# A change to a kernel

A Trainium2 kernel in Tile. Each change is traced through the code before it is run; then its result is given, and at the end why.

## The inputs

From the reference program:

~~~python
D_MODEL = 1024
BATCH = 1
SEQ = 512
DEPTH = 2
N_MIXERS = 2
HEAD_DIM = 128
N_MAIN_HEADS = 12
N_MEM_HEADS = 4
N_MEM = 256
INNER = (N_MAIN_HEADS + N_MEM_HEADS) * HEAD_DIM
MAIN_W = N_MAIN_HEADS * HEAD_DIM
MEM_W = N_MEM_HEADS * HEAD_DIM
RET_KEY_DIM = HEAD_DIM // 2
BLOCK_Q = 128
RET_CHUNK = 128
ROPE_BASE = 10000.0
EPS = 1e-6
NEG = -1e30
FOX_IN = 3 * MAIN_W + N_MAIN_HEADS + MEM_W + INNER
RET_IN = 2 * N_MAIN_HEADS * RET_KEY_DIM + MAIN_W + MEM_W + INNER
N_FOX = len(range(0, DEPTH, N_MIXERS))
N_RET = len(range(1, DEPTH, N_MIXERS))
kernel_name = "fox_retention_interleaved_hybrid"
_drawn_inputs = setup_inputs
def setup_inputs(seed: int = 0) -> dict:
    key = jax.random.key(seed)
    ks = jax.random.split(key, 10)
    f32 = jnp.float32
    x = jax.random.normal(ks[0], (BATCH, SEQ, D_MODEL), f32)
    mem = jax.random.normal(ks[1], (BATCH, N_MEM, D_MODEL), f32)
    norm_g = 1.0 + 0.02 * jax.random.normal(ks[2], (DEPTH, D_MODEL), f32)
    fox_w_in = jax.random.normal(ks[3], (N_FOX, D_MODEL, FOX_IN), f32) * D_MODEL ** -0.5
    fox_b_f = 3.0 + 0.5 * jax.random.normal(ks[4], (N_FOX, N_MAIN_HEADS), f32)
    ret_w_in = jax.random.normal(ks[5], (N_RET, D_MODEL, RET_IN), f32) * D_MODEL ** -0.5
    mem_norm_g = 1.0 + 0.02 * jax.random.normal(ks[6], (D_MODEL,), f32)
    w_mem_kv = jax.random.normal(ks[7], (DEPTH, D_MODEL, 2 * MEM_W), f32) * D_MODEL ** -0.5
    w_out = jax.random.normal(ks[8], (DEPTH, INNER, D_MODEL), f32) * INNER ** -0.5
    final_norm_g = 1.0 + 0.02 * jax.random.normal(ks[9], (D_MODEL,), f32)
    return {"x": x, "mem": mem, "norm_g": norm_g, "fox_w_in": fox_w_in, "fox_b_f": fox_b_f,
            "ret_w_in": ret_w_in, "mem_norm_g": mem_norm_g, "w_mem_kv": w_mem_kv,
            "w_out": w_out, "final_norm_g": final_norm_g}
def setup_inputs(seed=0):
    import zlib
    import numpy as np
    out = dict(_drawn_inputs(seed))
    spreads = {}
    factors = {'norm_g': 2.703, 'mem_norm_g': 8.0, 'final_norm_g': 2.846}
    for name, (base, spread) in spreads.items():
        noise = np.random.default_rng([zlib.crc32(name.encode()), seed]).standard_normal(out[name].shape)
        drawn = base * np.exp(spread * noise) if base else spread * noise
        out[name] = __import__('jax').numpy.asarray(drawn.astype(out[name].dtype))
    for name, factor in factors.items():
        out[name] = (out[name] * factor).astype(out[name].dtype)
    return out
~~~

## The kernel

This version passes the check below. Parts that the changes do not touch are left out, as marked.

~~~python
from contextlib import ExitStack, contextmanager
import math
import concourse.bass as bass
import concourse.tile as tile
from concourse import mybir
from concourse._compat import with_exitstack
F32 = mybir.dt.float32
F32R = mybir.dt.float32r
I32 = mybir.dt.int32
AF = mybir.ActivationFunctionType
ALU = mybir.AluOpType
PSUM = bass.MemoryType.PSUM
DRAM = bass.MemoryType.DRAM
D = 1024
S = 512
NMEM = 256
EPS = 1e-6
NEG_SCALE = -1.0 / math.sqrt(128.0)
BIG = 1e30
BUFS = dict(raw=4, w=4, qk=10, sqs=2, vv=7, gg=8, sz=2, pT=1, dd=5, p=2, cbc=2, km=6, acc=3, s=2, at=3)
TAGS = dict(acc="acc", s="s", t="at", o="at")
MANUAL = ("PE",)
TLS = False
PRIO = (-1, 0, -1, 4)
PBASE = 1000
SPAN5 = 17
SPAN5F = 16
WARM = 13
MAXK = 1.4
WT = 1088
@with_exitstack
def tile_hybrid(ctx, tc, x_in, mem_in, memT_in, g_cols, norm_g, fin_g, b_f, wv0, wp, index, consts, cosT, sinT, dec, out):
    nc = tc.nc
    P = 128
    KD = D // P
    NT = S // P
    cst = ctx.enter_context(tc.tile_pool(name="cst", bufs=1))
    xp = ctx.enter_context(tc.tile_pool(name="xp", bufs=1))
    wpool = ctx.enter_context(tc.tile_pool(name="wpool", bufs=BUFS["w"]))
    work = ctx.enter_context(tc.tile_pool(name="work", bufs=2))
    small = ctx.enter_context(tc.tile_pool(name="small", bufs=4))
    dram = ctx.enter_context(tc.tile_pool(name="dram", bufs=1, space=DRAM))
    psum = ctx.enter_context(tc.tile_pool(name="psum", bufs=1, space=PSUM))
    def ps_at(kind, shape, dt, name):
        tag = TAGS[kind]
        return psum.tile(shape, dt, name=name, tag=tag, bufs=BUFS[tag])
    V, A, G, PE = nc.vector, nc.scalar, nc.gpsimd, nc.tensor
    def mm_group(ps, terms):
        n = len(terms)
        for i, (l, r) in enumerate(terms):
            PE.matmul(ps, lhsT=l, rhs=r, start=(i == 0), stop=(i == n - 1))
    def split3(lh, ll, rh, rl):
        return [(lh, rh), (lh, rl), (ll, rh)]
# ... lines 54 to 56 left out
    def due(chunk):
        saved = tc.cur_priority
        tc.cur_priority = PBASE + int(chunk * 100)
        yield
        tc.cur_priority = saved
    def tile_(tag, shape, dt=F32):
        return work.tile(shape, dt, name=tag, bufs=BUFS[tag])
    csb = cst.tile([P, P], F32, name="csb")
    gc = cst.tile([P, KD], F32, name="gc")
    rbm = cst.tile([P, NMEM], F32, name="rbm")
    ident = csb[:, 0:P]
    nhalf = cst.tile([P, 1], F32, name="nhalf")
    G.memset(nhalf, -0.5)
    eps_t = cst.tile([P, 1], F32, name="eps_t")
    G.memset(eps_t, EPS)
    xt = [xp.tile([P, D], F32, name=f"x{t}") for t in range(NT)]
    hH = xp.tile([P, KD, S], F32R, name="hH")
    hL = xp.tile([P, KD, S], F32R, name="hL")
    km_d = [dram.tile([P, 2, NMEM], F32, name=f"kmd{h}") for h in range(4)]
    vm_d = [dram.tile([P, 2, 512], F32, name=f"vmd{i}") for i in range(2)]
    c_d = dram.tile([12, S], F32, name="c_d")
    st = {}
    def load(ap, tag="vv"):
        t = tile_(tag, [P, D])
        nc.sync.dma_start(out=t, in_=ap)
        return t
    def load_g(ap):
        return load(ap.partition_broadcast(P))
    order = []
    raws, pieces = {}, {}
    nload, nprep = [0], [0]
    def is_v0(key):
        return key[:3] == (0, "v", 0)
    def load_piece():
        i = nload[0]
        if i < len(order):
            key = order[i]
            raw = wpool.tile([P, WT], F32, name="raw", bufs=BUFS["raw"])
            if is_v0(key):
                nc.sync.dma_start(out=raw[:, :1072], in_=wv0[index[key]])
            else:
                nc.sync.dma_start(out=raw[:, :1024], in_=wp[index[key]])
            raws[key] = raw
            nload[0] += 1
    def prep_piece(between=()):
        i = nprep[0]
        if i < len(order):
            key = order[i]
            n = 1072 if is_v0(key) else 1024
            raw = raws.pop(key)
            H = wpool.tile([P, WT], F32R, name="wH", bufs=BUFS["w"])
            L = wpool.tile([P, WT], F32R, name="wL", bufs=BUFS["w"])
            if i == 0:
                V.tensor_copy(out=H[:, :512], in_=raw[:, :512])
                A.copy(out=H[:, 512:n], in_=raw[:, 512:n])
                for f in between:
                    f()
            else:
                A.copy(out=H[:, :n], in_=raw[:, :n])
            V.tensor_tensor(out=L[:, :n], in0=raw[:, :n], in1=H[:, :n].bitcast(F32), op=ALU.subtract)
            pieces[key] = (H, L)
            nprep[0] += 1
            load_piece()
    def retire(*keys):
        for k in keys:
            pieces.pop(k)
            with due(first_use.get(order[min(nprep[0], len(order) - 1)], 0) + PRIO[2]):
                prep_piece()
    retired = []
    def flush_retired():
        retire(*retired)
        retired.clear()
    def split_to(dH, dL, src, scale=None):
        if scale is None:
            A.copy(out=dH, in_=src)
            V.tensor_tensor(out=dL, in0=src, in1=dH.bitcast(F32), op=ALU.subtract)
        else:
            A.activation(dH, src, AF.Copy, scale=scale)
            V.scalar_tensor_tensor(out=dL, in0=src, scalar=scale, in1=dH.bitcast(F32), op0=ALU.mult, op1=ALU.subtract)
    def split_new(tag, src, scale=None):
        H, L = tile_(tag, [P, 512], F32R), tile_(tag, [P, 512], F32R)
        split_to(H, L, src, scale)
        return H, L
    def acc_tile():
        return ps_at("acc", [P, 512], F32, name="acc")
    def rstd_of(src, junk, name):
        ss = small.tile([P, 1], F32, name="ss")
        r = small.tile([P, 1], F32, name="rstd")
        r2 = small.tile([P, 1], F32, name=name, bufs=1)
        A.activation(junk, src, AF.Square, accum_out=ss)
        G.tensor_scalar(out=r, in0=ss, scalar1=1.0 / D, scalar2=EPS, op0=ALU.mult, op1=ALU.add)
        G.tensor_tensor(out=r2, in0=r, in1=nhalf, op=ALU.pow)
        return r2
    def spread(rs, dst):
        pb = ps_at("t", [P, 4, P], F32, name="pt")
        for i, r in enumerate(rs):
            PE.matmul(pb[:, i, :], lhsT=r.to_broadcast([P, P]), rhs=ident, start=True, stop=True)
        n = len(rs)
        A.copy(out=dst[:, :n * P], in_=pb[:, :n, :].rearrange("p n c -> p (n c)"))
    def normed(src, g, dst):
        ss = small.tile([P, 1], F32, name="ss")
        r = small.tile([P, 1], F32, name="rstd")
        r2 = small.tile([P, 1], F32, name="rstd2")
        junk = tile_("vv", [P, D]) if dst is src else dst
        A.activation(junk, src, AF.Square, accum_out=ss)
        G.tensor_scalar(out=r, in0=ss, scalar1=1.0 / D, scalar2=EPS, op0=ALU.mult, op1=ALU.add)
        G.tensor_tensor(out=r2, in0=r, in1=nhalf, op=ALU.pow)
        V.scalar_tensor_tensor(out=dst, in0=src, scalar=r2, in1=g, op0=ALU.mult, op1=ALU.mult)
    def transposes(xn, dests):
        for hf in range(2):
            pt = ps_at("t", [P, 4, P], F32, name="pt")
            for k in range(4):
                c = (hf * 4 + k) * P
                PE.transpose(pt[:, k, :], xn[:, c:c + P], ident)
            for dH, dL, ks in dests(hf):
                split_to(dH, dL, pt[:, ks, :])
    def norm_gen(t, g_key):
        xn = tile_("vv", [P, D])
        normed(xt[t], st[g_key], xn)
        yield
        transposes(xn, lambda hf: [(hH[:, hf * 4:hf * 4 + 4, t * P:(t + 1) * P],
                                    hL[:, hf * 4:hf * 4 + 4, t * P:(t + 1) * P], slice(0, 4))])
        yield
    def f_T(key, done):
        box = {}
        def part(i):
            H, L = pieces[key]
            if i == 0:
                box["ps"] = acc_tile()
            n = 0
            for a, b in ((H, hH), (H, hL), (L, hH)):
                for k in range(KD):
                    if n // 12 == i:
                        PE.matmul(box["ps"], lhsT=a[:, k * P:(k + 1) * P], rhs=b[:, k, :], start=(n == 0), stop=(n == 23))
                    n += 1
            if i == 1:
                done(box["ps"])
                retire(key)
        return [([key], lambda: part(0)), ([], lambda: part(1))]
    def f_q(l, kind, h, scale):
        def done(ps):
            st[l, kind, h] = split_new("qk", ps, scale)
        return f_T((l, kind, h), done)
    def f_z(l, h):
        def done(ps):
            sz = tile_("sz", [P, 512])
            A.activation(sz, ps, AF.Tanh, scale=0.5)
            V.scalar_tensor_tensor(out=sz, in0=sz, scalar=1.0, in1=ps, op0=ALU.add, op1=ALU.mult)
            st[l, "z", h] = sz
        return f_T((l, "z", h), done)
    def f_rot(l, kind, pr):
        def done(ps):
            r, sw = tile_("dd", [P, 512]), tile_("dd", [P, 512])
# ... lines 210 to 213 left out
            with due(now[0] + PRIO[3]):
# ... lines 215 to 217 left out
                for u in range(2):
                    a, b = slice(u * 64, u * 64 + 64), slice(64 - u * 64, 128 - u * 64)
                    H = tile_("qk", [P, 512], F32R)
# ... lines 221 to 224 left out
                    else:
                        L = tile_("qk", [P, 512], F32R)
# ... lines 227 to 231 left out
    def f_v(l, pr):
        keys = [(l, "v", pr, i) for i in range(2)]
        first = l == 0 and pr == 0
        n = 268 if first else 256
        per = 1 if first else 2
        box = {}
        def part(t):
            if t == 0:
                st[l, "v", pr] = [tile_("vv", [P, 4, 256], F32R) for _ in range(2)]
                if first:
                    st["fl"] = small.tile([P, NT, 12], F32, name="fl", bufs=1)
            vH, vL = st[l, "v", pr]
            if t % per == 0:
                box["ps"] = acc_tile()
            ps, u = box["ps"], t % per
            terms = []
            for i, key in enumerate(keys):
                H, L = pieces[key]
                for k4 in range(4):
                    k = i * 4 + k4
                    terms += split3(hH[:, k, t * P:(t + 1) * P], hL[:, k, t * P:(t + 1) * P],
                                    H[:, k4 * n:(k4 + 1) * n], L[:, k4 * n:(k4 + 1) * n])
            mm_group(ps[:, u * 256:u * 256 + n], terms)
            if u == per - 1:
                src = ps[:, :per * 256].rearrange("p (u c) -> p u c", u=per)
                split_to(vH[:, t + 1 - per:t + 1, :], vL[:, t + 1 - per:t + 1, :], src)
                if first:
                    V.tensor_tensor(out=st["fl"][:, t, :], in0=ps[:, 256:268], in1=bfb, op=ALU.add)
            if t == NT - 1:
                retire(*keys)
        return [(keys if t == 0 else [], lambda t=t: part(t)) for t in range(NT)]
    def f_v2(l, prs):
        keys = [(l, "v2", prs[0], i) for i in range(4)]
        box = {}
        def part(t, hf):
            if (t, hf) == (0, 0):
                for pr in prs:
                    st[l, "v", pr] = [tile_("vv", [P, 4, 256], F32R) for _ in range(2)]
            if hf == 0:
                box["ps"] = acc_tile()
            ps = box["ps"]
            ts = slice(t * P, (t + 1) * P)
            for i in (2 * hf, 2 * hf + 1):
                H, L = pieces[keys[i]]
                for k2 in range(2):
                    k, c = 2 * i + k2, slice(k2 * 512, (k2 + 1) * 512)
                    for n, (a, b) in enumerate(split3(hH[:, k, ts], hL[:, k, ts], H[:, c], L[:, c])):
                        PE.matmul(ps, lhsT=a, rhs=b, start=(k == 0 and n == 0), stop=(k == KD - 1 and n == 2))
                if t == NT - 1:
                    retire(keys[i])
            if hf:
                for u, pr in enumerate(prs):
                    vH, vL = st[l, "v", pr]
                    split_to(vH[:, t, :], vL[:, t, :], ps[:, u * 256:(u + 1) * 256])
        return [(keys[2 * hf:2 * hf + 2] if t == 0 else [], lambda t=t, hf=hf: part(t, hf)) for t in range(NT) for hf in range(2)]
    def out_terms(l, pc, heads, t, c0=0, c1=512):
        H, L = pc
        terms = []
        for k2, h in enumerate(heads):
            gH, gL = st[l, "g", h]
            c = slice(k2 * 512 + c0, k2 * 512 + c1)
            terms += split3(gH[:, t * P:(t + 1) * P], gL[:, t * P:(t + 1) * P], H[:, c], L[:, c])
        return terms
    def add_x(ps, t, c0, c1):
        dst = xt[t][:, c0:c1]
        V.tensor_tensor(out=dst, in0=ps, in1=dst, op=ALU.add)
    def out_block(l, pcs, heads, t, hf):
        ps = acc_tile()
        mm_group(ps, sum([out_terms(l, pc, heads[2 * i:2 * i + 2], t) for i, pc in enumerate(pcs)], []))
        add_x(ps, t, hf * 512, hf * 512 + 512)
    def f_out(l, pairs):
# ... lines 303 to 308 left out
                def fn(t=t, hf=hf, keys=keys):
                    for t2 in range(t, t + step):
                        out_block(l, [pieces[k] for k in keys], heads, t2, hf)
                    if t + step == NT:
                        retire(*keys)
                res.append((keys if t == 0 else [], fn))
        return res
    def f_out_last(l, prs, after, fine=False):
        keys = [(l, "o", pr, hf) for hf in range(2) for pr in prs]
        blocks = [(t, c, c + 512) for t in range(NT) for c in (0, 512)]
# ... lines 319 to 322 left out
        def terms(t, c0, c1):
            o = c0 // 512
            return sum([out_terms(l, pieces[l, "o", pr, o], (pr * 2, pr * 2 + 1), t, c0 - o * 512, c1 - o * 512) for pr in prs], [])
        def begin(blk):
            ps = acc_tile()[:, :blk[2] - blk[1]]
            for i, (a, b) in enumerate(terms(*blk)[:early]):
                PE.matmul(ps, lhsT=a, rhs=b, start=(i == 0), stop=False)
            opened[blk] = ps
        def finish(blk):
            ps = opened.pop(blk)
            for i, (a, b) in enumerate(terms(*blk)[early:]):
                PE.matmul(ps, lhsT=a, rhs=b, start=False, stop=(i == 2))
            add_x(ps, *blk)
            after(*blk)
        def fn(t):
            if t == 0:
                for b in ((blocks[0], blocks[2], blocks[1]) if len(prs) > 1 else blocks[:3]):
                    begin(b)
                flush_tail()
            for blk in blocks:
                if blk[0] == t:
                    if blk not in opened:
                        begin(blk)
                    finish(blk)
            if t == NT - 1:
                retired.extend(keys)
        return [(keys if t == 0 else [], lambda t=t: fn(t)) for t in range(NT)]
    def f_km(l, h):
        key = (l, "km", h)
        def fn():
            H, L = pieces[key]
            mT = st["mT"]
            ps = acc_tile()
            terms = []
            for w, c in ((H, 0), (H, 1), (L, 0)):
                for k in range(KD):
                    terms.append((w[:, k * P:(k + 1) * P], mT[k][c]))
            mm_group(ps[:, :NMEM], terms)
            kt = tile_("km" if l == 0 else "qk", [P, 2, NMEM], F32R)
            kn = tile_("dd", [P, 512])
            V.tensor_tensor(out=kn[:, :NMEM], in0=ps[:, :NMEM], in1=rbm, op=ALU.mult)
            split_to(kt[:, 0, :], kt[:, 1, :], kn[:, :NMEM])
            st[l, "km", h] = kt
            retire(key)
        return [([key], fn)]
    def f_vm(l, plan, first=False):
        box = {}
        seen = {}
        def part(steps, final):
            mT = st["mT"]
            if first and steps[0][0] == 0:
                H, L = pieces[l, "vm", 0]
                for _, b in steps:
                    box[b] = acc_tile()
                for w, halves in ((H, (0, 1)), (L, (0,))):
                    for _, b in steps:
                        for k2 in range(2):
                            for c in halves:
                                PE.matmul(box[b], lhsT=mT[k2][c][:, b * P:(b + 1) * P], rhs=w[:, k2 * 512:(k2 + 1) * 512],
                                          start=(w is H and k2 == 0 and c == 0), stop=False)
                retire((l, "vm", 0))
                steps = []
            for i, b in steps:
                H, L = pieces[l, "vm", i]
                if b not in box:
                    box[b] = acc_tile()
                n = 0
                for k2 in range(2):
                    k = 2 * i + k2
                    for a, w in split3(mT[k][0][:, b * P:(b + 1) * P], mT[k][1][:, b * P:(b + 1) * P],
                                       H[:, k2 * 512:(k2 + 1) * 512], L[:, k2 * 512:(k2 + 1) * 512]):
                        PE.matmul(box[b], lhsT=a, rhs=w, start=(i == 0 and n == 0), stop=(i == 3 and n == 5))
                        n += 1
                seen[i] = seen.get(i, 0) + 1
                if seen[i] == 2:
                    retire((l, "vm", i))
            if final:
                if l == 1:
                    vm = [t[:, :1024].rearrange("p (b c) -> p b c", b=2) for t in pt_tiles()]
                else:
                    vm = [tile_("vv", [P, 2, 512], F32R) for _ in range(2)]
                for b in range(2):
                    split_to(vm[0][:, b, :], vm[1][:, b, :], box[b], st["mr"][b])
                st[l, "vm"] = vm
        res, used = [], set()
        for steps in plan:
            keys = [(l, "vm", i) for i, _ in steps if i not in used]
            keys = list(dict.fromkeys(keys))
            used.update(i for i, _ in steps)
            res.append((keys, lambda steps=steps, f=steps is plan[-1]: part(steps, f)))
        return res
    def spill():
        for h in range(4):
            nc.sync.dma_start(out=km_d[h], in_=st[1, "km", h].bitcast(F32))
        for c in range(2):
            nc.sync.dma_start(out=vm_d[c], in_=st[1, "vm"][c].bitcast(F32))
    def km_load():
        for h in range(4):
            kt = tile_("km", [P, 2, NMEM], F32R)
            G.dma_start(out=kt, in_=km_d[h])
            st[1, "km", h] = kt
        for nm, ap in (("cos", cosT), ("sin", sinT)):
            st[nm] = tile_("km", [P, 512])
            nc.sync.dma_start(out=st[nm], in_=ap)
    def vm_load():
        vm = [tile_("vv", [P, 2, 512], F32R) for _ in range(2)]
        for c in range(2):
            G.dma_start(out=vm[c], in_=vm_d[c])
        st[1, "vm"] = vm
    def gate(l, h, o_ps):
        sz = st[l, "z", h]
        V.scalar_tensor_tensor(out=sz, in0=o_ps, scalar=0.5, in1=sz, op0=ALU.mult, op1=ALU.mult)
        st[l, "g", h] = split_new("gg", sz)
    def pt_tiles():
        return [work.tile([P, 1664], F32R, name=n, bufs=BUFS["pT"]) for n in ("pTH", "pTL")]
    def g_mem(l, h):
        qH, qL = st[l, "qm", h]
        km = st[l, "km", h]
        vH, vL = st[l, "vm"]
        ps = {}
        def score(ii):
# ... lines 444 to 447 left out
            nm = small.tile([P, 2], F32, name="nm")
            V.tensor_reduce(out=nm, in_=s, op=ALU.min, axis=mybir.AxisListType.X)
            p = tile_("p", [P, 2, 256])
            sm = small.tile([P, 2], F32, name="sm")
            for u in range(2):
                A.activation(p[:, u, :], s[:, u, :], AF.Exp, bias=nm[:, u:u + 1], scale=-1.0, accum_out=sm[:, u:u + 1])
            rs = small.tile([P, 2], F32, name="rs")
# ... lines 455 to 458 left out
        def trans(ii):
            p = ps[ii]
            pt = ps_at("t", [P, 2, 2, P], F32, name="pt")
            for u in range(2):
                for m in range(2):
                    PE.transpose(pt[:, m, u, :], p[:, u, m * P:(m + 1) * P], ident)
            c = slice(ii * 256, (ii + 1) * 256)
            split_to(pHv[:, :, c], pLv[:, :, c], pt.rearrange("p m u c -> p m (u c)"))
# ... lines 467 to 485 left out
    PTB = [0, 384, 768, 1152]
    def pv(o, v, u, pH, pL, js):
        vH, vL = v
        for j in js:
            c = slice(PTB[j] + j * P, PTB[j] + S)
            for i, (a, b) in enumerate(split3(vH[:, j, u * P:(u + 1) * P], vL[:, j, u * P:(u + 1) * P], pH[:, c], pL[:, c])):
                PE.matmul(o[:, j * P:], lhsT=a, rhs=b, start=(j == 0 and i == 0), stop=(j == NT - 1 and i == 2))
    def g_fox(l, h):
        pr, u = h // 2, h % 2
        ctm = st["ctm"]
        ps = {}
        cbc = tile_("cbc", [P, 512])
        nc.sync.dma_start(out=cbc, in_=c_d[h:h + 1, :].broadcast_to([P, S]))
        def score(i):
# ... lines 500 to 502 left out
            dd = tile_("dd", [P, 512])
# ... lines 504 to 508 left out
            nm = small.tile([P, 1], F32, name="nm")
# ... lines 510 to 512 left out
            sm = small.tile([P, 1], F32, name="sm")
            A.activation(p[:, :n], dd[:, :n], AF.Exp, bias=nm, scale=-1.0, accum_out=sm)
            rs = small.tile([P, 1], F32, name="rs")
# ... lines 516 to 518 left out
        def trans(i):
            p = ps[i]
            pt = ps_at("t", [P, 4, P], F32, name="pt")
            for j in range(i + 1):
                PE.transpose(pt[:, j, :], p[:, j * P:(j + 1) * P], ident)
            c0 = min(i, 1) * P
            view = [T[:, c0:c0 + 1536].rearrange("p (j r) -> p j r", r=384)[:, :i + 1, i * P - c0:(i + 1) * P - c0]
                    for T in (pH, pL)]
            split_to(view[0], view[1], pt[:, :i + 1, :])
# ... lines 528 to 552 left out
        def score(j):
            qH, qL = st[l, "q", h]
            k = st[l, "k", h][:, j * P:(j + 1) * P]
            n = S - j * P
            s = ps_at("s", [P, 512], F32, name="s")
            mm_group(s[:, :n], [(k, qH[:, j * P:]), (k, qL[:, j * P:])])
            p = tile_("p", [P, 512])
            V.tensor_tensor(out=p[:, :n], in0=s[:, :n], in1=dtab[:, :n], op=ALU.mult)
            c = slice(PTB[j] + j * P, PTB[j] + S)
            split_to(pH[:, c], pL[:, c], p[:, :n])
# ... lines 563 to 570 left out
        sq = tile_("p", [P, 512])
# ... lines 572 to 585 left out
        mm_group(sb, [(ones, x) for x in parts])
        y, t = tile_("dd", [P, 512]), tile_("dd", [P, 512])
        A.activation(y, sb, AF.Abs_reciprocal_sqrt, bias=eps_t, scale=1.0 / 128)
        A.activation(t, y, AF.Square)
        V.scalar_tensor_tensor(out=t, in0=sb, scalar=128 * EPS, in1=t, op0=ALU.add, op1=ALU.mult)
# ... lines 591 to 594 left out
        V.scalar_tensor_tensor(out=sz, in0=o, scalar=-0.25 / 128, in1=sz, op0=ALU.mult, op1=ALU.mult)
        V.tensor_tensor(out=sz, in0=sz, in1=y, op=ALU.mult)
# ... lines 597 to 600 left out
    def g_forget():
        def sm(name, dt=F32):
            return small.tile([P, NT, 12], dt, name=name, bufs=1)
        fl = st["fl"]
        ab, e, d, s2, lf = sm("ab"), sm("fe"), sm("fd"), sm("fs2"), sm("lf")
        V.tensor_scalar(out=ab, in0=fl, scalar1=-1.0, scalar2=None, op0=ALU.mult)
        V.tensor_tensor(out=ab, in0=ab, in1=fl, op=ALU.max)
        A.activation(e, ab, AF.Exp, scale=-1.0)
        V.tensor_scalar(out=d, in0=e, scalar1=2.0, scalar2=None, op0=ALU.add)
        V.reciprocal(out=d, in_=d)
        V.tensor_tensor(out=d, in0=d, in1=e, op=ALU.mult)
        V.tensor_tensor(out=s2, in0=d, in1=d, op=ALU.mult)
        V.tensor_scalar(out=e, in0=s2, scalar1=1.0 / 17, scalar2=None, op0=ALU.mult)
        for c in (15, 13, 11, 9, 7, 5, 3):
            V.scalar_tensor_tensor(out=e, in0=e, scalar=1.0 / c, in1=s2, op0=ALU.add, op1=ALU.mult)
        V.scalar_tensor_tensor(out=e, in0=e, scalar=1.0, in1=d, op0=ALU.add, op1=ALU.mult)
        V.tensor_scalar(out=fl, in0=fl, scalar1=0.0, scalar2=None, op0=ALU.min)
        V.scalar_tensor_tensor(out=lf, in0=e, scalar=-2.0, in1=fl, op0=ALU.mult, op1=ALU.add)
# ... lines 619 to 621 left out
        ps = ps_at("t", [P, NT, 12], F32, name="pt")
# ... lines 623 to 628 left out
        V.tensor_copy(out=ctm, in_=ps)
        st["ctm"] = ctm
        yield
        pc = ps_at("t", [P, NT, P], F32, name="pt")
        for t in range(NT):
            PE.transpose(pc[:12, t, :], ctm[:, t, :], ident)
        cT = tile_("dd", [P, 512])
        A.copy(out=cT[:12, :], in_=pc[:12].rearrange("p t c -> p (t c)"))
        nc.sync.dma_start(out=c_d, in_=cT[:12, :])
        yield
    OFF = dict(
        mem=(0, 1, 2, 3, 5, 6),
        fox=(0, 1, 2, 3, 4, 5, 7, 8),
        ret=(0, 1, 2, 3, 5, 6, 8, 9),
        retn=(0, 1, 2, 3, 5, 6, 8.8, 9.8),
        ret2=(0, 1, 2, 3, 5, 6, 8.8, 12),
        forget=(0, 2, 3),
        norm=(0, 2),
        memr=(0, 2.4),
        xload=(0, 1, 2, 3, 4),
    )
    GEN = dict(mem=g_mem, fox=g_fox, ret=g_ret, retn=g_ret, ret2=g_ret, forget=g_forget, norm=norm_gen, memr=lambda: memr_gen(), xload=lambda: xload_gen())
    cycles = []
    tail_jobs = []
    def flush_tail():
        for f in tail_jobs:
            f()
        tail_jobs.clear()
    def cycle(fillers, jobs=(), start=None, mode=None, last=False):
        cycles.append((fillers, jobs, start, mode, last))
    def attn_jobs(kind, l, heads, gap, base=0.0):
        return [(kind, (l, h), base + i * gap) for i, h in enumerate(heads)]
    def start_mem():
        nc.scalar.dma_start(out=gc, in_=g_cols)
        src = [tile_("vv", [P, 4, NMEM]) for _ in range(2)]
        rows = [tile_("vv", [P, D]) for _ in range(2)]
        nc.sync.dma_start(out=src[0], in_=memT_in[0])
        load_piece()
        nc.sync.dma_start(out=src[1], in_=memT_in[1])
        for _ in range(BUFS["raw"] - 1):
            load_piece()
        nc.sync.dma_start(out=csb, in_=consts[:, 0:P])
        for b in range(2):
            nc.sync.dma_start(out=rows[b], in_=mem_in[b * P:(b + 1) * P, :])
        st["msrc"], st["mrows"] = src, rows
        mT = [[tile_("gg", [P, 2, NMEM], F32R) for _ in range(2)] for _ in range(4)]
        st["mTt"] = mT
        st["mT"] = [(m[0][:, k, :], m[1][:, k, :]) for m in mT for k in range(2)]
    def mem_split(k):
        dH, dL = st["mT"][k]
        split_to(dH, dL, st["msrc"][k // 4][:, k % 4, :], gc[:, k:k + 1])
    def first_splits():
        ends = []
        for k in range(2):
            (dH, dL), src, g = st["mT"][k], st["msrc"][0][:, k, :], gc[:, k:k + 1]
            A.activation(dH, src, AF.Copy, scale=g)
            ends.append(lambda dH=dH, dL=dL, src=src, g=g: V.scalar_tensor_tensor(
                out=dL, in0=src, scalar=g, in1=dH.bitcast(F32), op0=ALU.mult, op1=ALU.subtract))
        prep_piece(ends)
    def memr_gen():
        st["mr"] = [rstd_of(st["mrows"][b], st["mrows"][b], f"mr{b}") for b in range(2)]
        yield
        spread(st["mr"], rbm)
        yield
    def xload_gen():
        st["g", 0] = load_g(norm_g[0])
        yield
        for t in range(NT):
            nc.sync.dma_start(out=xt[t], in_=x_in[t * P:(t + 1) * P, :])
            yield
    def build_layer(l):
        late = []
        M = "fox" if l == 0 else "ret"
        fq = (lambda pr: f_q(0, "q", pr * 2, NEG_SCALE) + f_q(0, "k", pr * 2, None) +
              f_q(0, "q", pr * 2 + 1, NEG_SCALE) + f_q(0, "k", pr * 2 + 1, None)) if l == 0 else (
              lambda pr: f_rot(1, "q", pr) + f_rot(1, "k", pr))
        qm = [f_q(l, "qm", h, NEG_SCALE) for h in range(4)]
        cycle(f_v(l, 0) + qm[0] + qm[1], start=("lead", l))
        f0 = fq(0)
        cycle(f_z(l, 12) + f_z(l, 13) + qm[2] + qm[3] + (f0[:2] if l else []),
              attn_jobs("mem", l, (0, 1), 4) + ([] if l else [("forget", (), 0)]), start=("mem", l))
        cycle((f0[2:] if l else []) + f_z(l, 14) + f_z(l, 15) + ([] if l else f0), attn_jobs("mem", l, (2, 3), 4),
              mode=6 if l else None)
        v2 = {pr: f_v2(l, (pr, pr + 1)) for pr in (1, 3)}
        for pr in range(6):
            f = v2[pr][4:] if pr in v2 else []
            z0, z1 = f_z(l, pr * 2), f_z(l, pr * 2 + 1)
            nq = fq(pr + 1) if pr < 5 else []
            if pr == 0:
                f = f + z0 + z1 + nq[:-2] + f_out(l, (6, 7)) + nq[-2:] + v2[1][:4]
            elif pr in (2, 4):
                o = f_out(l, (pr - 2, pr - 1))
                if pr == 2:
                    f = f + z0 + z1 + nq[:-2] + o + nq[-2:] + v2[3][:4]
                elif l == 0:
                    f = f + z0 + z1 + nq[:4] + o[:4] + nq[4:] + o[4:]
                else:
                    f, late = z0 + z1 + nq + o[:4], o[4:]
            elif pr == 5:
                f = f_v(l, 5) + (z0 + z1 + f_out(l, (4,)) if l == 0 else z0 + late + z1)
            elif l == 0:
                f = f + z0 + z1 + nq
            else:
                f = f + nq + z0 + z1
            heads = (pr * 2, pr * 2 + 1)
            if l == 0:
                cycle(f, attn_jobs("fox", l, heads, 6), mode=SPAN5F if pr == 5 else None, last=pr == 5)
            else:
                base = 4 if pr == 0 else 0
                cycle(f, attn_jobs("ret2" if pr in (1, 3) else "retn" if pr < 5 else "ret", l, heads, 7, base),
                      mode=SPAN5 if pr == 5 else 14 + base, last=pr == 5)
    cycle(f_vm(1, [[(i, 0), (i, 1)] for i in range(4)], first=True) +
          sum([f_km(1, h) for h in range(4)], []), [("memr", (), 1.5), ("xload", (), 0.5)], mode=8)
    cycle(sum([f_km(0, h) for h in range(4)], []) + f_vm(0, [[(i, 0), (i, 1)] for i in range(4)]),
          [("norm", (t, ("g", 0)), 2.0 * t) for t in range(NT)], start="x", mode=9)
    build_layer(0)
    cycle(f_out_last(0, (5,), lambda *a: None), [("norm", (t, ("g", 1)), t + 0.5) for t in range(NT)],
          start="l1", mode=4)
    build_layer(1)
    fin = {}
    def after1(t, c0, c1):
        last = t == NT - 1
        rows = slice(t * P, (t + 1) * P)
        src, g = xt[t][:, c0:c1], st["g", 2]
        if c0 == 0:
            fin[t] = tile_("vv", [P, D])
        y = fin[t]
        def one(name):
            return small.tile([P, 1], F32, name=name, bufs=4)
        junk = tile_("dd", [P, 512])[:, :c1 - c0]
        if last and c0 > 0:
            r = one("rstdf")
# ... lines 761 to 775 left out
        A.activation(junk, src, AF.Square, scale=1.0 / 32, accum_out=ss)
# ... lines 777 to 779 left out
        G.tensor_tensor(out=r, in0=ss, in1=fin[t, "r"] if c0 else eps_t, op=ALU.add)
# ... lines 781 to 785 left out
        r2 = one("rstd2")
        G.tensor_tensor(out=r2, in0=r, in1=nhalf, op=ALU.pow)
        def scale():
            V.scalar_tensor_tensor(out=y, in0=xt[t], scalar=r2, in1=g, op0=ALU.mult, op1=ALU.mult)
            nc.sync.dma_start(out=out[rows, :], in_=y)
# ... lines 791 to 794 left out
        for keys, _ in fillers:
# ... lines 796 to 798 left out
    def emit():
# ... lines 800 to 802 left out
        warm = tile_("dd", [P, 512], F32R)
        V.memset(warm.bitcast(F32), 0.0)
        A.activation(small.tile([P, 1], F32, name="ss"), eps_t, AF.Copy, scale=1.0)
        wps = acc_tile()
        for i in range(WARM):
            PE.matmul(wps, lhsT=warm[:, :P], rhs=warm, start=(i == 0), stop=(i == WARM - 1))
        with tc.manual_schedule(engines={mybir.EngineType.DVE, mybir.EngineType.Pool, mybir.EngineType.Activation}):
            for i in range(4):
# ... lines 811 to 815 left out
                    first_splits()
        carry = []
        for ci, (fillers, jobs, start, mode, last) in enumerate(cycles):
            if start == ("lead", 0):
                spill()
                lead.close()
                tro = tile_("dd", [P, 2 * P])
                tc.keep_in_program_order(nc.sync.dma_start(out=tro, in_=consts[:, P:3 * P]))
                tc.keep_in_program_order(A.copy(out=tri, in_=tro[:, :P]))
                tc.keep_in_program_order(A.copy(out=ones, in_=tro[:, P:]))
                nc.sync.dma_start(out=bfb, in_=b_f.partition_broadcast(P))
            elif start == "l1":
                st["g", 1] = load_g(norm_g[1])
            elif start == "end":
                st["g", 2] = load_g(fin_g)
                end.enter_context(tc.manual_schedule(engines={mybir.EngineType.DVE, mybir.EngineType.Pool, mybir.EngineType.Activation}))
            elif start == ("lead", 1):
                km_load()
            elif start == ("mem", 1):
                vm_load()
            nF = len(fillers)
            ev = []
            for kind, args, base in jobs:
                box = {}
                def step(kind=kind, args=args, box=box):
                    if "g" not in box:
                        box["g"] = GEN[kind](*args)
                    with due(now[0] + PRIO[0]):
                        next(box["g"])
# ... lines 845 to 850 left out
            if start == "l1":
                ev.append([nF + 1.2, flush_retired])
            ev = sorted(carry + ev, key=lambda e: e[0])
            for c in range(nF):
                with due(now[0] + PRIO[1]):
                    fillers[c][1]()
                now[0] += 1
                while ev and ev[0][0] < c + 1:
                    ev.pop(0)[1]()
            carry = []
            if last:
                tail_jobs.extend(e[1] for e in ev[-1:])
                for e in ev[:-1]:
                    e[1]()
            else:
                carry = [[p - nF, f] for p, f in ev]
    end = ExitStack()
    tri = cst.tile([P, P], F32R, name="tri")
    ones = cst.tile([P, P], F32R, name="ones")
    bfb = cst.tile([P, 12], F32, name="bfb")
    engines = {"PE": mybir.EngineType.PE, "ACT": mybir.EngineType.Activation, "DVE": mybir.EngineType.DVE,
               "POOL": mybir.EngineType.Pool}
    with tc.manual_schedule(engines={engines[e] for e in MANUAL}):
        emit()
        end.close()
def _tcols(w, c):
    return w[:, c:c + 128].reshape(8, 128, 128).transpose(1, 0, 2).reshape(128, 1024)
def _vcols(w, cols, kper):
    import numpy as np
    a = np.concatenate([w[:, c0:c1] for c0, c1 in cols], axis=1)
    n = a.shape[1]
    a = a.reshape(8 // kper, kper, 128, n).transpose(0, 2, 1, 3)
    return [x.reshape(128, kper * n) for x in a]
def _orows(w, pr, hf):
    return _cat([w[h * 128:(h + 1) * 128, hf * 512:(hf + 1) * 512] for h in (pr * 2, pr * 2 + 1)])
def _cat(xs):
    import numpy as np
    return np.concatenate(xs, axis=1)
def kernel(x, mem, norm_g, fox_w_in, fox_b_f, ret_w_in, mem_norm_g, w_mem_kv, w_out, final_norm_g):
# ... lines 890 to 894 left out
    pcs, index = [], {}
    def add(a, *key):
        index[key] = len(pcs)
        pcs.append(a)
    wv0 = _vcols(fw, [(3072, 3328), (4608, 4620)], 4)
    for l, w, q0, k0, v0, m0, z0 in ((0, fw, 0, 1536, 3072, 4620, 5132), (1, rw, 0, 768, 1536, 3072, 3584)):
# ... lines 901 to 920 left out
        for pr in range(8):
            for hf in range(2):
                add(_orows(wo[l], pr, hf), l, "o", pr, hf)
    wp = np.stack(pcs)
    pos = np.arange(512, dtype=np.float32)
    inv = (1.0 / (np.float32(10000.0) ** (np.arange(32, dtype=np.float32) / np.float32(32)))).astype(np.float32)
    ang = (inv[:, None] * pos[None, :]).astype(np.float32)
    cos, sin = np.cos(ang), np.sin(ang)
    cosT = np.concatenate([cos] * 4, axis=0).astype(np.float32)
    sinT = np.concatenate([-sin, sin] * 2, axis=0).astype(np.float32)
    lg = np.log1p(-np.exp2(-5.0 - np.arange(12, dtype=np.float64)))
    diff = np.arange(512)[None, :] - np.arange(128)[:, None]
    dec = np.where(diff[None] >= 0, 0.125 * np.exp(lg[:, None, None] * np.maximum(diff, 0)[None]), 0.0).astype(np.float32)
    idx = np.arange(128)
    consts = np.concatenate([np.eye(128), (idx[:, None] <= idx[None, :]).astype(np.float64), np.ones((128, 128))],
                            axis=1).astype(np.float32)
    xs, ms = np.asarray(x)[0], np.asarray(mem)[0]
    memT = ms.T.reshape(2, 4, 128, 256).transpose(0, 2, 1, 3)
    gcols = np.asarray(mem_norm_g).reshape(8, 128).T
    ins = [("x", xs), ("mem", ms), ("memT", memT), ("gcols", gcols), ("norm_g", np.asarray(norm_g)),
           ("final_norm_g", np.asarray(final_norm_g)),
           ("fox_b_f", np.asarray(fox_b_f)[0]), ("wv0", np.stack(wv0)), ("wp", wp),
           ("consts", consts), ("cosT", cosT), ("sinT", sinT), ("dec", dec)]
    nc = bacc.Bacc("TRN2", target_bir_lowering=False, num_devices=1, dynamic_dma_scratch_size=4096)
    arrays, aps = {}, []
    for name, a in ins:
        a = np.ascontiguousarray(a)
        arrays[f"in_{name}_dram"] = a
        aps.append(nc.dram_tensor(f"in_{name}_dram", a.shape, mybir.dt.from_np(a.dtype), kind="ExternalInput").ap())
    o = nc.dram_tensor("out_0_dram", (512, 1024), F32, kind="ExternalOutput").ap()
    xa, ma, mta, gca, ng, fg, bf, v0, wpa, ca, ct, st, de = aps
    with tile.TileContext(nc, schedule_with_timeline_sim=TLS) as tc:
        tile_hybrid(tc, xa, ma, mta, gca, ng, fg, bf, v0, wpa, index, ca, ct, st, de, o)
    r = run_bass_kernel_spmd(nc, [arrays], core_ids=[0])
    return r.results[0]["out_0_dram"][None]
~~~

## The check

Each version is built for the chip and then run in the instruction-level simulator with its race detector on. The run must end, and the outputs must be finite and agree with the reference within bounds. A version can fail by a data race, a semaphore race, a deadlock, NaN or inf, wrong values, a read of memory that it has not written, or a refusal by the build. The simulator fills memory that was never written with NaN and refuses most reads of bytes that still belong to an earlier tile. Tile gives a tile its slot at its first write; tiles of one tag take their slots in the order in which the code first writes them, while other ready work may be reordered; a deadlock over slots is found when the kernel is built. The race detector takes semaphore waits and drains, with what follows from them, as order. Queue order serves between TensorE's matmuls and transposes, except in the row-tile case below; on another engine it does not order a compute instruction's write after an earlier compute instruction's read, whatever the distance. It also counts as data races, when nothing orders them, two engines on one PSUM bank and 32-partition quadrant, reads included; two matmuls from different row tiles of one tiling mode into one bank and quadrant; and two Pool instructions in which different Q7 cores both read or both write the same 16 partitions, the cores being counted from each operand's start partition. A wait on an engine's compute instruction covers its earlier compute instructions. Most reads of SBUF or PSUM bytes last written under another tensor's name are refused, padding included.

## Change 1, to the kernel above

~~~diff
--- before.py
+++ after.py
@@ -29,7 +29,7 @@
 MAXK = 1.4
 WT = 1088
 @with_exitstack
-def tile_hybrid(ctx, tc, x_in, mem_in, memT_in, g_cols, norm_g, fin_g, b_f, wv0, wp, index, consts, cosT, sinT, dec, out):
+def tile_hybrid(ctx, tc, x_in, memT_in, g_cols, norm_g, fin_g, b_f, wv0, wp, index, consts, cosT, sinT, dec, out):
     nc = tc.nc
     P = 128
     KD = D // P
@@ -65,6 +65,7 @@
     gc = cst.tile([P, KD], F32, name="gc")
     rbm = cst.tile([P, NMEM], F32, name="rbm")
     ident = csb[:, 0:P]
+    ones = cst.tile([P, P], F32R, name="ones")
     nhalf = cst.tile([P, 1], F32, name="nhalf")
     G.memset(nhalf, -0.5)
     eps_t = cst.tile([P, 1], F32, name="eps_t")
@@ -94,6 +95,9 @@
             raw = wpool.tile([P, WT], F32, name="raw", bufs=BUFS["raw"])
             if is_v0(key):
                 nc.sync.dma_start(out=raw[:, :1072], in_=wv0[index[key]])
+            elif i == 0:
+                for c in (0, 512):
+                    nc.sync.dma_start(out=raw[:, c:c + 512], in_=wp[index[key], :, c:c + 512])
             else:
                 nc.sync.dma_start(out=raw[:, :1024], in_=wp[index[key]])
             raws[key] = raw
@@ -370,17 +374,19 @@
         seen = {}
         def part(steps, final):
             mT = st["mT"]
-            if first and steps[0][0] == 0:
-                H, L = pieces[l, "vm", 0]
-                for _, b in steps:
-                    box[b] = acc_tile()
+            if first and steps[0][0] < 2:
+                i = steps[0][0]
+                H, L = pieces[l, "vm", i]
+                if i == 0:
+                    for _, b in steps:
+                        box[b] = ps_at("s", [P, 512], F32, name="s")
                 for w, halves in ((H, (0, 1)), (L, (0,))):
-                    for _, b in steps:
-                        for k2 in range(2):
+                    for k2 in range(2):
+                        for _, b in steps:
                             for c in halves:
-                                PE.matmul(box[b], lhsT=mT[k2][c][:, b * P:(b + 1) * P], rhs=w[:, k2 * 512:(k2 + 1) * 512],
-                                          start=(w is H and k2 == 0 and c == 0), stop=False)
-                retire((l, "vm", 0))
+                                PE.matmul(box[b], lhsT=mT[2 * i + k2][c][:, b * P:(b + 1) * P], rhs=w[:, k2 * 512:(k2 + 1) * 512],
+                                          start=(i == 0 and w is H and k2 == 0 and c == 0), stop=False)
+                retire((l, "vm", i))
                 steps = []
             for i, b in steps:
                 H, L = pieces[l, "vm", i]
@@ -397,13 +403,18 @@
                 if seen[i] == 2:
                     retire((l, "vm", i))
             if final:
-                if l == 1:
-                    vm = [t[:, :1024].rearrange("p (b c) -> p b c", b=2) for t in pt_tiles()]
+                def finish():
+                    if l == 1:
+                        vm = [t[:, :1024].rearrange("p (b c) -> p b c", b=2) for t in pt_tiles()]
+                    else:
+                        vm = [tile_("vv", [P, 2, 512], F32R) for _ in range(2)]
+                    for b in range(2):
+                        split_to(vm[0][:, b, :], vm[1][:, b, :], box[b], st["mr"][b])
+                    st[l, "vm"] = vm
+                if first:
+                    st["vmfin"] = finish
                 else:
-                    vm = [tile_("vv", [P, 2, 512], F32R) for _ in range(2)]
-                for b in range(2):
-                    split_to(vm[0][:, b, :], vm[1][:, b, :], box[b], st["mr"][b])
-                st[l, "vm"] = vm
+                    finish()
         res, used = [], set()
         for steps in plan:
             keys = [(l, "vm", i) for i, _ in steps if i not in used]
@@ -644,7 +655,7 @@
         ret2=(0, 1, 2, 3, 5, 6, 8.8, 12),
         forget=(0, 2, 3),
         norm=(0, 2),
-        memr=(0, 2.4),
+        memr=(0, 2.6, 3.6),
         xload=(0, 1, 2, 3, 4),
     )
     GEN = dict(mem=g_mem, fox=g_fox, ret=g_ret, retn=g_ret, ret2=g_ret, forget=g_forget, norm=norm_gen, memr=lambda: memr_gen(), xload=lambda: xload_gen())
@@ -661,16 +672,17 @@
     def start_mem():
         nc.scalar.dma_start(out=gc, in_=g_cols)
         src = [tile_("vv", [P, 4, NMEM]) for _ in range(2)]
-        rows = [tile_("vv", [P, D]) for _ in range(2)]
-        nc.sync.dma_start(out=src[0], in_=memT_in[0])
+        nc.sync.dma_start(out=src[0][:, :2, :], in_=memT_in[0, :, :2, :])
+        load_piece()
+        nc.sync.dma_start(out=src[0][:, 2:, :], in_=memT_in[0, :, 2:, :])
         load_piece()
         nc.sync.dma_start(out=src[1], in_=memT_in[1])
-        for _ in range(BUFS["raw"] - 1):
+        nc.sync.dma_start(out=csb, in_=consts[:, 0:P])
+        st["ones"] = tile_("dd", [P, P])
+        nc.sync.dma_start(out=st["ones"], in_=consts[:, 2 * P:3 * P])
+        for _ in range(BUFS["raw"] - 2):
             load_piece()
-        nc.sync.dma_start(out=csb, in_=consts[:, 0:P])
-        for b in range(2):
-            nc.sync.dma_start(out=rows[b], in_=mem_in[b * P:(b + 1) * P, :])
-        st["msrc"], st["mrows"] = src, rows
+        st["msrc"] = src
         mT = [[tile_("gg", [P, 2, NMEM], F32R) for _ in range(2)] for _ in range(4)]
         st["mTt"] = mT
         st["mT"] = [(m[0][:, k, :], m[1][:, k, :]) for m in mT for k in range(2)]
@@ -686,7 +698,28 @@
                 out=dL, in0=src, scalar=g, in1=dH.bitcast(F32), op0=ALU.mult, op1=ALU.subtract))
         prep_piece(ends)
     def memr_gen():
-        st["mr"] = [rstd_of(st["mrows"][b], st["mrows"][b], f"mr{b}") for b in range(2)]
+        A.copy(out=ones, in_=st["ones"])
+        sq = [tile_("vv", [P, 4, NMEM]) for _ in range(2)]
+        for i in range(2):
+            A.activation(sq[i], st["msrc"][i], AF.Square)
+        G.tensor_tensor(out=sq[0], in0=sq[0], in1=sq[1], op=ALU.add)
+        G.tensor_tensor(out=sq[0][:, :2, :], in0=sq[0][:, :2, :], in1=sq[0][:, 2:, :], op=ALU.add)
+        G.tensor_tensor(out=sq[0][:, 0, :], in0=sq[0][:, 0, :], in1=sq[0][:, 1, :], op=ALU.add)
+        sh = tile_("dd", [P, 2, NMEM], F32R)
+        split_to(sh[:, 0, :], sh[:, 1, :], sq[0][:, 0, :])
+        yield
+        pb = ps_at("t", [P, 2, 16], F32, name="pt")
+        ss2 = small.tile([P, 2, 1], F32, name="ss2", bufs=1)
+        st["mr"] = []
+        for b in range(2):
+            mm_group(pb[:, b, :], [(sh[:, c, b * P:(b + 1) * P], ones[:, :16]) for c in range(2)])
+        A.copy(out=ss2, in_=pb[:, :, 0:1])
+        for b in range(2):
+            r, r2 = small.tile([P, 1], F32, name="rstd"), small.tile([P, 1], F32, name=f"mr{b}", bufs=1)
+            G.tensor_scalar(out=r, in0=ss2[:, b, :], scalar1=1.0 / D, scalar2=EPS, op0=ALU.mult, op1=ALU.add)
+            G.tensor_tensor(out=r2, in0=r, in1=nhalf, op=ALU.pow)
+            st["mr"].append(r2)
+        st["vmfin"]()
         yield
         spread(st["mr"], rbm)
         yield
@@ -738,7 +771,7 @@
                 cycle(f, attn_jobs("ret2" if pr in (1, 3) else "retn" if pr < 5 else "ret", l, heads, 7, base),
                       mode=SPAN5 if pr == 5 else 14 + base, last=pr == 5)
     cycle(f_vm(1, [[(i, 0), (i, 1)] for i in range(4)], first=True) +
-          sum([f_km(1, h) for h in range(4)], []), [("memr", (), 1.5), ("xload", (), 0.5)], mode=8)
+          sum([f_km(1, h) for h in range(4)], []), [("memr", (), 1.2), ("xload", (), 0.5)], mode=8)
     cycle(sum([f_km(0, h) for h in range(4)], []) + f_vm(0, [[(i, 0), (i, 1)] for i in range(4)]),
           [("norm", (t, ("g", 0)), 2.0 * t) for t in range(NT)], start="x", mode=9)
     build_layer(0)
@@ -819,10 +852,9 @@
             if start == ("lead", 0):
                 spill()
                 lead.close()
-                tro = tile_("dd", [P, 2 * P])
-                tc.keep_in_program_order(nc.sync.dma_start(out=tro, in_=consts[:, P:3 * P]))
-                tc.keep_in_program_order(A.copy(out=tri, in_=tro[:, :P]))
-                tc.keep_in_program_order(A.copy(out=ones, in_=tro[:, P:]))
+                tro = tile_("dd", [P, P])
+                tc.keep_in_program_order(nc.sync.dma_start(out=tro, in_=consts[:, P:2 * P]))
+                tc.keep_in_program_order(A.copy(out=tri, in_=tro))
                 nc.sync.dma_start(out=bfb, in_=b_f.partition_broadcast(P))
             elif start == "l1":
                 st["g", 1] = load_g(norm_g[1])
@@ -866,7 +898,6 @@
                 carry = [[p - nF, f] for p, f in ev]
     end = ExitStack()
     tri = cst.tile([P, P], F32R, name="tri")
-    ones = cst.tile([P, P], F32R, name="ones")
     bfb = cst.tile([P, 12], F32, name="bfb")
     engines = {"PE": mybir.EngineType.PE, "ACT": mybir.EngineType.Activation, "DVE": mybir.EngineType.DVE,
                "POOL": mybir.EngineType.Pool}
@@ -937,7 +968,7 @@
     xs, ms = np.asarray(x)[0], np.asarray(mem)[0]
     memT = ms.T.reshape(2, 4, 128, 256).transpose(0, 2, 1, 3)
     gcols = np.asarray(mem_norm_g).reshape(8, 128).T
-    ins = [("x", xs), ("mem", ms), ("memT", memT), ("gcols", gcols), ("norm_g", np.asarray(norm_g)),
+    ins = [("x", xs), ("memT", memT), ("gcols", gcols), ("norm_g", np.asarray(norm_g)),
            ("final_norm_g", np.asarray(final_norm_g)),
            ("fox_b_f", np.asarray(fox_b_f)[0]), ("wv0", np.stack(wv0)), ("wp", wp),
            ("consts", consts), ("cosT", cosT), ("sinT", sinT), ("dec", dec)]
@@ -948,8 +979,8 @@
         arrays[f"in_{name}_dram"] = a
         aps.append(nc.dram_tensor(f"in_{name}_dram", a.shape, mybir.dt.from_np(a.dtype), kind="ExternalInput").ap())
     o = nc.dram_tensor("out_0_dram", (512, 1024), F32, kind="ExternalOutput").ap()
-    xa, ma, mta, gca, ng, fg, bf, v0, wpa, ca, ct, st, de = aps
+    xa, mta, gca, ng, fg, bf, v0, wpa, ca, ct, st, de = aps
     with tile.TileContext(nc, schedule_with_timeline_sim=TLS) as tc:
-        tile_hybrid(tc, xa, ma, mta, gca, ng, fg, bf, v0, wpa, index, ca, ct, st, de, o)
+        tile_hybrid(tc, xa, mta, gca, ng, fg, bf, v0, wpa, index, ca, ct, st, de, o)
     r = run_bass_kernel_spmd(nc, [arrays], core_ids=[0])
     return r.results[0]["out_0_dram"][None]
~~~

### Trace

1. Hunks in order.
- Signature: `mem_in` is dropped.
- `ones` (F32R, pool cst, [128,128]) is created earlier.
- `load_piece`: piece 0 arrives by two DMAs of 512 columns.
- `f_vm`: with `first`, steps 0 and 1 share one branch. The boxes come from tag "s" (2 PSUM banks), and the loop order changes to k2, then b.
- `final`: evacuation becomes `finish`, stored in `st["vmfin"]` when `first`.
- `OFF["memr"]` goes from (0, 2.4) to (0, 2.6, 3.6).
- `start_mem`: `rows` is gone, src[0] loads in two halves, and csb loads earlier. `st["ones"]` is a "dd" tile.
- `memr_gen`: three stages. Squares go into two "vv" tiles, then Pool adds, a split into a "dd" tile, a matmul with ones into a "t" bank, `ss2`, `mr0`/`mr1`, `vmfin`, then `spread` into `rbm`.
- The memr base goes from 1.5 to 1.2.
- ("lead", 0): of tri and ones, only tri is loaded. The later `ones` allocation is removed.
- Host: "mem" leaves `ins` and the unpack.

2. Host arguments. `ins` now has 12 entries: x, memT, gcols, norm_g, final_norm_g, fox_b_f, wv0, wp, consts, cosT, sinT, dec. The unpack has 12 names in the same order. The call passes xa, mta, gca, ng, fg, bf, v0, wpa, index, ca, ct, st, de, o: 14 values for 14 parameters after `tc`. This matches.

3. Piece 0. Does `in_=wp[index[key], :, c:c + 512]` cover every column read? c = 0 and 512 give columns 0 to 1023. `prep_piece` at i == 0 reads `raw[:, :512]` and `raw[:, 512:n]` with n = 1024. All are written.

4. Source loads. `src[0][:, :2, :]` and `src[0][:, 2:, :]` cover k = 0..3, and src[1] is loaded whole. Raw loads: one, one, then BUFS["raw"] - 2 = 2, for a total of 4 in 4 slots. `csb` is still written by consts columns 0..127. `st["ones"]` takes columns 256..383, which is `np.ones` in the host concatenation.

5. PSUM banks: acc 3 + s 2 + at 3 = 8. Boxes b = 0, 1 occupy both "s" banks until `finish`. Who else wants "s" meanwhile? The printed users are `score` in attention, which starts in later cycles. The km tiles use acc and `pb` uses at. The boxes are evacuated at the second memr stage, so no slot cycle appears there.

6. Accumulation. For i = 0: `start=(i == 0 and w is H and k2 == 0 and c == 0)` is true once per box, and each box has its own bank. H with halves 0 and 1 and L with half 0 give the three split terms. For i = 1, mT index 2*1 + k2 = 2, 3, with start false. For i = 2, 3 the general branch has `b not in box` false, start false, and stop at i = 3, n = 5. Retires: i = 0 and 1 in the branch, 2 and 3 by `seen`. All eight k are summed exactly once.

7. The sum of squares. `sq[i]` = Square(msrc[i]), [128,4,256]. sq[0] += sq[1] leaves 4 slices, the next add leaves 2, and the next leaves 1. With 128 partitions this covers 8 × 128 = 1024 features of raw mem. `mem_split` reads msrc but does not scale it in place. The matmul lhsT = sh[:, c, b*128:(b+1)*128] against `ones[:, :16]` gives per-row sums on the output partitions. `pb[:, :, 0:1]` is [128,2,1], matching `ss2`. The scale 1/D and EPS are as in `rstd_of`. The Pool operands are all in SBUF, and the PSUM read is on ScalarE, so rule 3 of the PSUM page in the Trainium skill (GpSimd cannot touch PSUM) is kept.

8. `vv` slots: src 2, sq 2, norm_g 1, giving 5 of 7 before the norm tiles. `dd` slots: warm, `st["ones"]`, `sh` and the `kn` tiles in 5. Each has its last reader traced soon after. No hold-up shows.

9. Event times against fillers. The cycle has fillers 0..3 from `f_vm(1, ...)` (four plan entries) and fillers 4..7 from `f_km(1, 0..3)`, so nF = 8 with `mode=8`. The loop is: run `fillers[c][1]()`, then `while ev and ev[0][0] < c + 1: ev.pop(0)[1]()`. The lines that build `ev` (845 to 850) are left out. If mode is a span, the scale nF/mode is 8/8 = 1, and positions are base + offset.
- Before the change: 1.5 and 1.5 + 2.4 = 3.9. The second fires after c = 3 because 3.9 < 4, so `rbm` is written before filler 4.
- After the change: 1.2, 3.8 and 4.8.

10. Trips after the change. c = 1: 1.2 < 2, stage one. c = 3: the last plan entry runs `part(steps, True)` and sets `st["vmfin"]`, then 3.8 < 4 fires stage two, which finds it. Here 4.8 < 4 is false. c = 4: filler 4 runs `f_km(1, 0)`, which emits `V.tensor_tensor(out=kn[:, :NMEM], in0=ps[:, :NMEM], in1=rbm, op=ALU.mult)`. Only afterwards does 4.8 < 5 fire `spread(st["mr"], rbm)`.

11. Does anything else write `rbm` before filler 4? It is `cst.tile([P, NMEM], F32, name="rbm")`. Printed uses are the read in `f_km` and the write through `spread`. No memset or DMA names it. The first traced access is therefore a read of an unwritten tile. Priorities cannot cure it: dependencies follow the traced order, so the later `A.copy` in `spread` is a write after that read, never its producer.

12. Could the unseen event lines move the position? With an equal shift x, stage two needs 3.8 - x ≥ 3 so that `vmfin` exists, while stage three needs 4.8 - x < 4. These give x ≤ 0.8 and x > 0.8, which is impossible. A pure scale s must lie between 3/3.8 = 0.789 and 4/4.8 = 0.833. Nothing printed suggests such a value for nF 8 and mode 8. The "l1" cycle (nF 4, mode 4) also fits scale 1: norm 3 ends at 3.5 + 2 = 5.5, carried as 1.5, ahead of part 3 of `f_v`.

13. Remaining places. `ones` is written in stage one from `st["ones"]`, before `mm_group` in stage two and long before g_ret. `tri` still comes from columns 128..255 and `tro` is [P, P], matching it. In `f_vm(0, ...)`, `first` is False, so `finish()` runs at once at a point where `st["mr"]` exists.

14. Weighing. The arithmetic, banks and argument lists hold. The moved third memr stage places the only write of `rbm` after the first `f_km` has read it. This is certain on any schedule if positions are base + offset. The key tile for layer 1 head 0 would be scaled by unwritten bytes. The simulator would meet it as a read of never-written memory. A less likely form is the builder stopping first, since a tile gets its slot only at its first write. The forecast is a failure by an unwritten read of `rbm`.

Verdict before the run: it reads memory that it has not written, or goes out of bounds (chance of passing: 7 in 100).

### Result

The version read memory that it had not written, or went out of bounds.

~~~text
RuntimeError: Attempt to read data for sbuf tensor rbm_77 (id: 8) accessed memory that's uninitialized
~~~

## Trying a fix

Step 10 found this fault. The message's `rbm_77` is the SBUF tile `rbm` of step 11; its 77 and id 8 are labels, not positions. The third offset, 3.6, set it off: this repair traces `spread` before filler 4, and after stage two.

~~~diff
--- before.py
+++ after.py
@@ -656,5 +656,5 @@
         forget=(0, 2, 3),
         norm=(0, 2),
-        memr=(0, 2.6, 3.6),
+        memr=(0, 2.6, 2.7),
         xload=(0, 1, 2, 3, 4),
     )
~~~

With base 1.2 the third stage stands at 3.9, the position from which the passing kernel wrote `rbm`, and after stage two at 3.8, so `st["mr"]` exists. Both stages then precede filler 4. Two tiles of tag "at" in close succession fit its 3 banks, and no tile is added. What remains is a later fault that the unwritten read hid, in the new sum of squares or evacuation; step 7 makes that unlikely. Chance of passing: 90 in 100.

The patched version passed the check.

The run confirms that `spread` now precedes filler 4's read; the patched version was not run on a chip. The forecast's 3.9 takes positions as base plus offset, a guess at left-out lines stated as fact, though the passing run fits it. The patch cures the fault. It gives up the later third stage: with TensorE in `MANUAL`, the matmuls of `spread` now stand ahead of filler 4's. No second printed place needs mending.

## Why change 1 failed

Tile draws dependencies from traced order, so in straight code a write traced after a read can never feed it. Before the change the offset 2.4 on base 1.5 put the write ahead of filler 4. On a chip, where the version was not run, the layer-1 head-0 memory keys would by the code be scaled by leftover SBUF bytes.

The trace in hindsight. The forecast was right. Steps 9 and 10 decided it; recounted, they stand. Step 9 rested on the left-out lines that build `ev`; step 12 bounded them for an equal shift and for a pure scale only, and both the message and the pass of the patched version fit base plus offset. The result settles step 14's open doubt: the build did not stop on the unwritten tile, the simulator refused the read. The trace named no second fault, and none showed. The slot and bank checks in steps 5 and 8 are not contradicted by the patched version, which keeps those lines.

To carry over. When a change splits a generator into more stages or moves its offsets, recompute the position of each stage against the filler loop and confirm that the stage writing a shared tile is traced before the first filler or stage that reads it.
